# A change to a kernel

A Trainium2 kernel in raw Bass. Each change is traced through the code before it is run; then its result is given, and at the end why.

## The inputs

From the reference program:

~~~python
D_MODEL = 1024
BATCH = 1
SEQ = 512
DEPTH = 2
CHUNK = 64
Q_BLOCK = 128
D_MIX = D_MODEL
SSD_WIDTH = D_MIX // 2
SSD_HEAD_DIM = 64
SSD_HEADS = SSD_WIDTH // SSD_HEAD_DIM
SSD_GROUPS = 2
SSD_HPG = SSD_HEADS // SSD_GROUPS
SSD_STATE = 128
SSD_CONV = 4
SSD_CONV_DIM = SSD_WIDTH + 2 * SSD_GROUPS * SSD_STATE
SSD_IN = SSD_WIDTH + SSD_CONV_DIM + SSD_HEADS
FOX_WIDTH = D_MIX // 4
FOX_HEAD_DIM = 64
FOX_HEADS = FOX_WIDTH // FOX_HEAD_DIM
FOX_IN = 3 * FOX_WIDTH + FOX_HEADS
SCONV_WIDTH = D_MIX - SSD_WIDTH - FOX_WIDTH
SCONV_K = 3
SCONV_IN = 3 * SCONV_WIDTH
D_IN_PROJ = SSD_IN + FOX_IN + SCONV_IN
D_FF = 2816
ALPHA = (2 * DEPTH) ** 0.25
BETA = (8 * DEPTH) ** -0.25
LN_EPS = 1e-5
RMS_EPS = 1e-5
N_SUB = 3
_first_inputs = first_inputs
_narrow_inputs = first_inputs
GRID_W = 64
CTX_LEN = 256
N_MIXERS = 2
GQA_HEADS = 16
GQA_KV_HEADS = 4
GQA_GROUP = GQA_HEADS // GQA_KV_HEADS
GQA_HEAD_DIM = D_MODEL // GQA_HEADS
MLA_HEADS = 16
MLA_Q_RANK = (3 * D_MODEL) // 8
def setup_inputs(seed=0):
    out = dict(first_inputs(seed))
    for name, value in second_inputs(seed + 1).items():
        if name != "x":
            out[name + "_2"] = value
    return out
def setup_inputs(seed=0):
    import zlib
    import numpy as np
    out = dict(_drawn_inputs(seed))
    spreads = {}
    factors = {'fox_f_bias': 4.432,
     'ctx_2': 4.912,
     'gqa_q_norm_2': 8.0,
     'gqa_k_norm_2': 8.0,
     'mla_q_norm_2': 8.0,
     'mla_kv_norm_2': 8.0}
    for name, (base, spread) in spreads.items():
        noise = np.random.default_rng([zlib.crc32(name.encode()), seed]).standard_normal(out[name].shape)
        drawn = base * np.exp(spread * noise) if base else spread * noise
        out[name] = __import__('jax').numpy.asarray(drawn.astype(out[name].dtype))
    for name, factor in factors.items():
        out[name] = (out[name] * factor).astype(out[name].dtype)
    return out
~~~

## The kernel

This version passes the check below. Parts that the changes do not touch are left out, as marked.

~~~python
from contextlib import ExitStack
import concourse.bass as bass
from concourse import mybir
F32 = mybir.dt.float32
F32R = mybir.dt.float32r
ALU = mybir.AluOpType
ACT = mybir.ActivationFunctionType
AX_X = mybir.AxisListType.X
P = 128
D = 1024
DC = D // P
SEQ = 512
CTX = 256
KEYS = SEQ + CTX
HALF = 256
NT_OF = {"lat": SEQ, "ctx": CTX}
GROUPS = ((0, 1), (1, 2), (2, 4), (4, 6), (6, 8))
# ... lines 18 to 24 stand in the diff
RAW = 4
UNROLL = 4
ALPHA = float((2 * DEPTH) ** 0.25)
LN_EPS, RMS_EPS, NORM_EPS = 1e-5, 1e-5, 1e-6
SSD_H, SSD_P = 8, 64
FOX_H, HD = 4, 64
XBC, FQ, FK, Z, CG, XIN, BG = 0, 8, 10, 12, 16, 18, 20
NPROJ, NX = 22, 8
NEG = -1e30
GQA_KV = 4
HEADS = 16
ROPE = 32
QC, KVC = 3, 2
MOD = 24
ADA_UNITS = MOD // 2
DIRECT = (0, 4, 2, 6, 3)
IN_ORDER = (0, 4, 6, 2, 3)
EARLY = (1, 5, 7)
SUMS_BANK = {0: 6, 4: 6, 2: 4, 6: 4, 3: 5, 1: 7, 5: 7, 7: 7}
LOG1P = [1.0 / (2 * k + 1) for k in range(8)]
class Linear:
    def __init__(self, name, n, tpu, kc, evac, out=P, streams=("lat",), src="h", row=0, dst=None):
        self.name, self.n, self.tpu, self.kc, self.evac, self.out = name, n, tpu, kc, evac, out
        self.streams, self.src, self.row, self.dst = streams, src, row, dst
        self.ada = []
        self.width = tpu * kc * out
        self.tiles = row if row else tpu
        self.events = 1 if evac == "gateup" else self.tiles
        self.nbuf = 4 if row or (self.tiles >= 2 and len(streams) == 1) else 2
        self.norm = None
        self.extra = 0
        self.gate = {}
        self.halved = None
class Seg:
    def __init__(self, lo, hi, m, u0, a0, p0):
        self.lo, self.hi, self.m, self.u0, self.a0, self.p0 = lo, hi, m, u0, a0, p0
class Part:
    def __init__(self, st, c0, idx, nidx):
        self.st, self.c0, self.idx, self.nidx = st, c0, idx, nidx
        self.cs = slice(c0, c0 + HALF)
class Norm:
    def __init__(self, name, eps, m, streams=("lat",)):
# ... lines 67 to 72 stand in the diff
    def lin(*a, **k):
        s.append(("lin", Linear(*a, **k)))
    def norm(*a):
        s.append(("norm", Norm(*a)))
    def ffn(l, which):
        for g, nc in enumerate(FF_GROUPS):
# ... lines 79 to 85 stand in the diff
        lin(f"mix_x_{l}", NX // 2, 2, DC, "copy", dst="proj")
        lin(f"mix_dt_{l}", 1, 1, DC, "copy", out=SSD_H + FOX_H)
        lin(f"mix_v_{l}", 1, 1, DC, "rowcopy", out=FOX_H * HD, row=4, dst="vrow")
        lin(f"mix_p_{l}", (NPROJ - NX) // 2, 2, DC, "copy")
        s[-1][1].nbuf = 2
        lin(f"mix_out_{l}", DC // 2, 2, DC, "resid")
        norm(f"b1_{l}_1", LN_EPS, 3 * l + 2)
        ffn(l, 2)
        norm(f"b1_{l}_2", LN_EPS, 3 * l + 3)
    lin("gqa_q", DC // 2, 2, DC, "copy", streams=both, dst="q")
    lin("gqa_k", 1, 2, DC, "copy", streams=both, dst="k")
    lin("gqa_v", 1, 1, DC, "rowcopy", out=GQA_KV * HD, row=6, streams=both, dst="gv")
    s.append(("gqa",))
    lin("gqa_o", DC // 2, 2, DC, "resid", streams=both)
    norm("b2_0_0", NORM_EPS, 7, both)
    for g in range(FF2 // P // G2):
        lin(f"mlp_in_0_{g}", G2 // 2, 2, DC, "relu2", streams=both)
        lin(f"mlp_out_0_{g}", DC // 2, 2, G2, "resid", src="hid", streams=both)
    norm("b2_0_1", NORM_EPS, 8, both)
    lin("mla_ckv", 1, KVC, DC, "copy", streams=both, dst="ckv")
    lin("mla_kpe", 1, 1, DC, "copy", streams=both, dst="kpe")
    lin("mla_cq", QC, 1, DC, "copy", dst="cq")
    lin("mla_v", 2, 1, KVC, "rowcopy", out=512, row=6, streams=both, src="ckvn", dst="mv")
    lin("mla_qpe", 1, 4, QC, "copy", src="cqn", dst="qpe")
    lin("mla_q", 2, 4, QC, "copy", src="cqn", dst="mq")
    lin("mla_k", 1, 8, KVC, "copy", streams=both, src="ckvn", dst="mk")
    s.append(("mla",))
    lin("mla_o", DC // 2, 2, DC, "resid")
    norm("b2_1_0", NORM_EPS, 9)
    for g in range(FF2 // P // G2):
        lin(f"mlp_in_1_{g}", G2 // 2, 2, DC, "relu2")
        lin(f"mlp_out_1_{g}", DC // 2, 2, G2, "resid", src="hid")
    norm("b2_1_1", NORM_EPS, None)
    return s
def vectors(m):
    return 1 if m < 6 else 2
def ada_parts(m):
    return DC * vectors(m) - 1
def number(sched):
    units = tiles = events = 0
    ada = len(EARLY)
    parts = len(EARLY) * ada_parts(0)
    m, u0 = 0, len(DIRECT) + len(EARLY)
    unit_tiles = []
    last_bank = 0
# ... lines 131 to 133 left out
    for j, item in enumerate(sched):
# ... lines 135 to 142 left out
        if item[0] in ("norm", "ctx_in"):
# ... lines 144 to 147 left out
                for st in nm.streams:
                    side[st] ^= 1
            nm.side = dict(side)
            for st in nm.streams:
                for c0 in range(0, NT_OF[st], HALF):
                    nm.parts.append(Part(st, c0, n_parts, n_normed if item[0] == "norm" else None))
                    n_parts += 1
                    n_normed += item[0] == "norm"
    for item in sched:
        if item[0] in ("norm", "ctx_in"):
            item[1].asum = ada
            assert item[1].m is None or m > item[1].m, item[1].name
        if item[0] == "lin":
            ln = item[1]
            ln.g0, ln.t0, ln.e0 = units, tiles, events
            lo = 0
            while lo < ln.n and m < 10 and (ln.evac == "gateup" or ln.name == "ffn1_out_0_0" if m < 8 else
                                            ln.name.startswith("mlp")):
                hi = min(ln.n, lo + ADA_UNITS - u0)
                ln.ada.append(Seg(lo, hi, m, u0, ada, parts))
                u0, ada, parts = u0 + hi - lo, ada + hi - lo, parts + (hi - lo) * ada_parts(m)
                if u0 == ADA_UNITS:
                    m, u0 = m + 1, 0
                lo = hi
            ln.asum = ada
            ln.e_first = events - 1 if last_bank else events
            last_bank = (ln.row - 1) % 4 if ln.row else (ln.n * ln.tpu - 1) % ln.nbuf
            for i in range(ln.n):
                units += 1
                tiles += ln.tiles
                unit_tiles.append(tiles)
            events += ln.n * ln.events + ln.extra
    return unit_tiles
def steps(eng, lo, hi):
    full = (hi - lo) // UNROLL
    first = 0
    if full >= 2:
        with eng.Fori(0, full) as it:
            for u in range(UNROLL):
                yield it, u, it * UNROLL + (lo + u)
        first = full * UNROLL
    for i in range(first, hi - lo):
# ... lines 190 to 195 stand in the diff
def at(i, n=1):
    return bass.ds(i, n)
def param_table():
    cols, n = {}, 0
    def add(name, width):
        nonlocal n
        cols[name] = (n, width)
        n += width
    add("c1", DC)
    add("c2", 2 * DC)
    for m in range(10):
        add(f"ada_b_{m}", MOD)
    for name in ["in"] + [f"b1_{l}_{i}" for l in range(DEPTH) for i in range(3)] + \
            [f"b2_{l}_{i}" for l in range(DEPTH) for i in range(2)]:
        add(f"ln_g_{name}", DC)
        add(f"ln_b_{name}", DC)
    for l in range(DEPTH):
        add(f"conv_w_{l}", 8 * 4)
        add(f"conv_b_{l}", 8)
        add(f"ssd_d_{l}", 4)
        add(f"norm_g_{l}", 4)
        add(f"sconv_w_{l}", 2 * 3)
        add(f"dt_bias_{l}", SSD_H + FOX_H)
        add(f"a_log_{l}", SSD_H)
    add("q_norm", 1)
    add("k_norm", 1)
    add("mq_norm", QC)
    add("mkv_norm", KVC)
    return cols, n
def build(nc, t_in, out):
    sched = schedule()
# ... lines 227 to 235 stand in the diff
            for d in shape[1:]:
                size *= d
            used[name] = (offset, offset + size)
            assert offset + size <= arena_bytes, (name, offset + size)
            return nc.alloc_sbuf_tensor_at(name, shape, dt, offset=base + offset)
        def after(*names):
            return (max(used[n][1] for n in names) + 31) // 32 * 32
        def sem(name):
            return ctx.enter_context(nc.semaphore(name))
        x_lat = place("x_lat", [P, DC, SEQ], F32, 0)
        h_hi = place("h_hi", [P, DC, SEQ], F32R, after("x_lat"))
        h_lo = place("h_lo", [P, DC, SEQ], F32R, after("h_hi"))
        raw = place("raw", [P, RAW, SLOT], F32, after("h_lo"))
        w_hi = place("w_hi", [P, 2, SLOT], F32R, after("raw"))
        w_lo = place("w_lo", [P, 2, SLOT], F32R, after("w_hi"))
        par = place("par", [P, n_params], F32, after("w_lo"))
        ident = place("ident", [P, P], F32, after("par"))
        ones = place("ones", [P, P], F32, after("ident"))
        tri = place("tri", [P, P], F32, after("ones"))
        past = place("past", [P, 4, P], F32, after("tri"))
        negmask = place("negmask", [P, P], F32, after("past"))
        blocks = place("blocks", [P, P], F32, after("negmask"))
        swaps = place("swaps", [P, 2, P], F32, after("blocks"))
        c_act = place("c_act", [P, 3 * DC], F32, after("swaps"))
        mod_lat = place("mod_lat", [P, 2, MOD], F32, after("c_act"))
        mod_ctx = place("mod_ctx", [P, 2, MOD], F32, after("mod_lat"))
        aff_lat = place("aff_lat", [P, 2 * DC], F32, after("mod_ctx"))
        aff_ctx = place("aff_ctx", [P, 2 * DC], F32, after("aff_lat"))
        eps_t = place("eps_t", [P, 3], F32, after("aff_ctx"))
        nmax = place("nmax", [P, HEADS], F32, after("eps_t"))
        psumr = place("psumr", [P, HEADS], F32, after("nmax"))
        ctx0 = (after("psumr") + 63) // 64 * 64
        x_ctx = place("x_ctx", [P, DC, CTX], F32, ctx0)
        hc_hi = place("hc_hi", [P, DC, CTX], F32R, after("x_ctx"))
# ... lines 270 to 277 stand in the diff
        hidc_lo = place("hidc_lo", [P, G2, CTX], F32R, after("hidc_hi"))
        gate_t = place("gate_t", [P, 2, SEQ], F32, after("hid_lo"))
        val_t = place("val_t", [P, 2, SEQ], F32, after("gate_t"))
        relu_t = place("relu_t", [P, 2, KEYS], F32, after("hidc_lo"))
        ada_acc = place("ada_acc", [P, 2, 2, 2 * P], F32, after("val_t"))
        assert after("ada_acc") <= used["kept"][0] and after("relu_t") <= after("val_t")
        sq_a = {"lat": place("sq_a_lat", [P, DC, SEQ], F32, A)}
        sq_a["ctx"] = place("sq_a_ctx", [P, DC, CTX], F32, after("sq_a_lat"))
        sq_h = {"lat": place("sq_h_lat", [P, DC, SEQ], F32, used["h_lo"][0]),
                "ctx": place("sq_h_ctx", [P, DC, CTX], F32, used["hc_lo"][0])}
        slab = [place(f"slab_{i}", [P, SLOT], F32, ctx0 + 4 * SLOT * i if i < 3 else used["hid_lo"][0] + 4 * SLOT * (i - 3))
                for i in range(len(DIRECT))]
        assert after("slab_2") <= A and after("slab_4") <= used["hid_lo"][1]
        inv_d = place("inv_d", [P, P], F32, after("sq_a_lat"))
        assert after("inv_d") <= used["hid_lo"][0]
        x_sum, m0, ssum, rstd = {}, {}, {}, {}
        free = after("hid_lo")
        for st in ("lat", "ctx"):
            for n, d in (("x_sum", x_sum), ("m0", m0), ("ssum", ssum), ("rstd", rstd)):
                d[st] = place(f"{n}_{st}", [P, NT_OF[st]], F32, free)
                free = after(f"{n}_{st}")
        assert free <= used["kept"][0]
        lin_of = {item[1].name: item[1] for item in sched if item[0] == "lin"}
        n_halved = 0
        for before, item in zip(sched, sched[1:]):
            if before[0] in ("start", "norm") and item[0] == "lin" and len(item[1].streams) == 1 and item[1].tpu == 2:
                item[1].halved = n_halved
                n_halved += 1
        proj = place("proj", [P, NPROJ, SEQ], F32, A)
        vrow = place("vrow", [P, 4, FOX_H * HD], F32, after("proj"))
        xrow = place("xrow", [P, 4, SSD_H * SSD_P], F32, after("vrow"))
        brow = place("brow", [P, 4, 2 * P], F32, after("xrow"))
        dtcol = place("dtcol", [P, SEQ], F32, used["xrow"][0])
        sp = {n: place(f"sp_{n}", [P, 4, 12], F32, after("brow") + 192 * (i + 1))
              for i, n in enumerate(["v", "n", "e", "d", "z", "z2", "p", "dt"])}
        a_row = place("a_row", [P, 4, SSD_H], F32, after("sp_dt"))
        logf = place("logf", [P, 4, FOX_H], F32, after("a_row"))
        a_head = place("a_head", [P, SSD_H], F32, after("logf"))
        cacc = place("cacc", [P, 4, SEQ], F32, used["raw"][0] + 2 * 4 * SLOT)
        grow = place("grow", [P, 10 * P], F32R, after("cacc"))
        crow = place("crow", [P, SEQ], F32R, after("grow"))
        fqk_hi = place("fqk_hi", [P, 4, SEQ], F32R, used["cacc"][0])
# ... lines 320 to 334 left out
        assert after("heads_r") <= A
# ... lines 336 to 339 left out
        q_t = place("q_t", [P, DC, KEYS], F32, A)
# ... lines 341 to 373 left out
        mk = place("mk", [P, DC, KEYS], F32, A)
# ... lines 375 to 381 left out
        ksq = place("ksq", [P, KVC, KEYS], F32, A)
        csq = place("csq", [P, QC, SEQ], F32, after("ksq"))
        qpe = place("qpe", [P, 4, SEQ], F32, A)
# ... lines 385 to 389 left out
        assert after("mv_hi") <= A
# ... lines 391 to 412 left out
        ps = ctx.enter_context(nc.psum_tensor("ps", [P, 8, SEQ], F32))
# ... lines 414 to 420 left out
        NT = NT_OF
# ... lines 422 to 424 left out
        def operand(ln, st):
            if ln.src == "hid":
                return HID[st] if ln.name.startswith("mlp") else (hid_hi, hid_lo)
            if ln.name == "mla_o":
                return h_hi, my_lo
            if ln.src == "ckvn":
                return ckvn_hi[:, :, COL0[st]:COL0[st] + NT[st]], ckvn_lo[:, :, COL0[st]:COL0[st] + NT[st]]
            return {"h": H[st], "cqn": (cqn_hi, cqn_lo)}[ln.src]
# ... lines 433 to 437 left out
        def dest(ln, st, i):
            c0, n = COL0[st], NT[st]
            return {"proj": lambda: proj[:, at(i), :], "q": lambda: q_t[:, at(i), c0:c0 + n],
                    "k": lambda: k_t[:, at(i), c0:c0 + n]}[ln.dst]()
        def row_dest(ln, unit, t):
            return {"vrow": lambda: vrow[:, t, :], "gv": lambda: gv[:, t, :]}[ln.dst]()
        def squares_of(norm, st):
            return (sq_h if norm.prev and norm.prev.src == "hid" else sq_a)[st]
        def last_bank(ln, part):
            if part.st == "ctx":
                return 3
            if len(ln.streams) == 1 and ln.norm.next and len(ln.norm.next.streams) > 1:
                return 0 if part.c0 else 1
            return 2 if part.c0 else tile_bank(ln, DC - 1, "lat") if len(ln.streams) > 1 else 3
        def tile_bank(ln, tile, st):
            return tile % ln.nbuf + (2 if st == "ctx" else 0)
# ... lines 454 to 483 left out
        s_tile = sem("tile_ready")
# ... lines 485 to 488 left out
        s_evac = sem("tile_evacuated")
# ... lines 490 to 609 left out
        class Mixer:
            def __init__(self, l):
                self.l = l
                self.x, self.dt, self.v, self.p, self.out = (lin_of[f"mix_{n}_{l}"] for n in ("x", "dt", "v", "p", "out"))
# ... lines 614 to 626 left out
        class Attention:
# ... lines 628 to 643 left out
            def out(self, i, half):
                s, st, q0, _, _ = self.units[i]
# ... lines 646 to 674 left out
        CUSTOM = tuple(lin_of[f"mix_{n}_{l}"] for l in range(DEPTH) for n in ("dt", "v")) + (lk, lv, lkpe, lcq, lmv, lqpe, lmq, lmk)
# ... lines 676 to 679 left out
        class Walk:
            def __init__(self):
                self.mixer = 0
                self.hid = 0
# ... lines 684 to 721 left out
        def _(eng):
# ... lines 723 to 829 left out
        def _(eng):
# ... lines 831 to 843 left out
            const(eng.affine_select(out=ident[:, :], in_=ident[:, :], compare_op=ALU.not_equal, fill=1.0, base=0,
                                    pattern=[[-1, P]], channel_multiplier=1))
            const(eng.affine_select(out=tri[:, :], in_=ones[:, :], compare_op=ALU.is_ge, fill=0.0, base=0,
                                    pattern=[[1, P]], channel_multiplier=-1))
            const(eng.affine_select(out=past[:, 3, :], in_=past[:, 3, :], compare_op=ALU.is_gt, fill=0.0, base=0,
                                    pattern=[[-1, P]], channel_multiplier=1))
            const(eng.affine_select(out=negmask[:, :], in_=negmask[:, :], compare_op=ALU.is_ge, fill=NEG, base=0,
# ... lines 851 to 878 left out
            def modulated(norm):
                eng.wait_ge(s_vec, w.vec + (7 if norm.name else 3) * len(norm.streams))
                for part in norm.parts:
                    x, h32 = X[part.st], sq_h[part.st]
                    g, b, _, _ = affine(norm, part.st)
# ... lines 884 to 888 left out
            def next_x(norm, parts=None):
                for part in parts or norm.parts:
                    x = X[part.st]
                    for k in range(DC):
                        eng.wait_ge(s_nhi, DC * part.idx + k + 1)
                        eng.wait_ge(s_n32, DC * part.idx + k + 1)
                        if norm.name:
                            _, _, g, b = affine(norm, part.st)
# ... lines 897 to 916 left out
            def gqa_rope(norm):
# ... lines 918 to 921 left out
                def by_cosine(j):
                    x, _ = job(j)
# ... lines 924 to 940 left out
                for step, first in ((1, 0), (-1, HD - 1)):
                    eng.wait_ge(g_tab, n[0])
                    table(eng.affine_select(out=gsel[0:HEADS, :], in_=gsel[0:HEADS, :], compare_op=ALU.is_ge, fill=0.0,
                                            base=first, pattern=[[step, DC * P]], channel_multiplier=-step * HD))
# ... lines 945 to 1042 left out
        def _(eng):
# ... lines 1044 to 1065 left out
            def round_half(ln, h):
                slot, c = ln.g0 % 2, weight_half(ln, h)
                if h == 0:
                    eng.wait_ge(s_tile, ln.t0 + ln.tiles)
# ... lines 1070 to 1090 left out
            def gate_of(ln, i, pos):
                eng.wait_ge(s_tile, i * 2 + (ln.t0 + 2))
                eng.activation(gate_t[:, pos % 2, 0:SEQ], ps[:, tile_bank(ln, 2 * pos, "lat"), :], ACT.Silu)\
                   .then_inc(s_gate, 1)
            def gated(ln, i, pos):
                eng.wait_ge(s_evac, i + (ln.e0 + 1))
                eng.activation(hid_hi[:, at(i), :], val_t[:, pos % 2, 0:SEQ].unsqueeze(1), ACT.Copy)\
# ... lines 1098 to 1103 left out
            def evacuate(ln, i, it, pos):
# ... lines 1105 to 1107 left out
                elif ln.evac == "relu2":
                    for q in range(2):
                        eng.wait_ge(s_tile, i * 2 + (ln.t0 + q + 1))
                        eng.wait_ge(s_hid, i * 2 + (w.hid + q - 1))
                        for st in ln.streams:
                            a = eng.activation(relu_t[:, q, COL0[st]:COL0[st] + NT[st]],
                                               ps[:, tile_bank(ln, 2 * pos + q, st), 0:NT[st]], ACT.Relu)
# ... lines 1115 to 1121 left out
            def rectified(ln, i, pos, q):
                eng.wait_ge(s_tile, i * 2 + (ln.t0 + q + 1))
                eng.wait_ge(s_hid, i * 2 + (w.hid + q - 1))
                for st in ln.streams:
                    a = eng.activation(relu_t[:, q, COL0[st]:COL0[st] + NT[st]],
                                       ps[:, tile_bank(ln, 2 * pos + q, st), 0:NT[st]], ACT.Relu)
# ... lines 1128 to 1134 left out
            def both_streams(ln, following):
                relu = ln.evac == "relu2"
                for i in range(2, ln.n + 2):
# ... lines 1138 to 1141 left out
                    if i < ln.n:
                        eng.wait_ge(s_tile, (i - 1) * ln.tiles + ln.t0)
# ... lines 1144 to 1148 left out
                if relu:
                    w.hid += ln.n * ln.events
            def linear(ln, following):
# ... lines 1152 to 1156 left out
                for lo, hi, _ in runs(ln, 2, lag + (ln.halved is not None), ln.n):
                    for it, u, i in steps(eng, lo, hi):
                        eng.wait_ge(s_tile, (i - 2) * ln.tiles + (ln.t0 + ln.tiles))
# ... lines 1160 to 1162 left out
                if ln.evac in ("gateup", "relu2"):
                    w.hid += ln.n * ln.events
# ... lines 1165 to 1201 left out
            def modulated(norm, part, k0, k1):
                x, hi = X[part.st], H[part.st][0]
                g, b, _, _ = affine(norm, part.st)
# ... lines 1205 to 1233 left out
            def start(norm):
                g, b, _, _ = affine(norm, "lat")
# ... lines 1236 to 1252 left out
            def linear_then_norm(ln):
                norm = ln.norm
                for i in range(2, ln.n):
                    eng.wait_ge(s_tile, ln.t0 + (i - 1) * ln.tiles)
# ... lines 1257 to 1274 left out
            def mixer(mx):
                M, l, lp = w.mixer, mx.l, mx.p
                c0 = 24 * M
# ... lines 1278 to 1286 left out
                def silu(pr):
                    eng.wait_ge(m_conv, c0 + 6 * (pr + 1))
# ... lines 1289 to 1353 left out
                src = {}
                for t in range(4):
                    src[t] = (proj[:, t, :], m_rn, 6 * M + 3 * (t // 2) + 2 + t % 2)
                for t in range(2):
                    src[4 + t] = (proj[:, FQ + t, :], m_fy, 16 * M + 8 * (t + 1))
                    src[6 + t] = (proj[:, BG + t, :], s_evac, lp.e0 + NTILE - 1 + t)
                def rounded(t):
                    eng.wait_ge(src[t][1], src[t][2])
                    eng.activation(y_hi[:, t, :] if t < 4 else h_hi[:, t, :], src[t][0], ACT.Copy).then_inc(s_hhi, 1)
# ... lines 1363 to 1406 left out
            def gqa_projections():
                def square(j):
                    x, _ = job(j)
# ... lines 1410 to 1427 left out
            def mla_projections():
# ... lines 1429 to 1431 left out
                def root(n, c0, width, chunks):
                    eng.wait_ge(l_ms, n)
                    eng.activation(rcol[:, c0:c0 + width], ps[:, 6, c0:c0 + width], ACT.Sqrt, scale=1.0 / (chunks * P),
# ... lines 1435 to 1445 left out
                for t in range(KVC):
                    eng.wait_ge(s_tile, lkv.t0 + t + 1)
                    for st in lkv.streams:
                        c = slice(COL0[st], COL0[st] + NT[st])
                        a = rounded_and_squared(ckvn_hi[:, t, c], ksq[:, t, c], tile_bank(lkv, t, st), NT[st],
# ... lines 1451 to 1613 left out
        def _(eng):
# ... lines 1615 to 1656 left out
            def linear(ln, before, norm, before_it, first_only=False):
                def chunk_ready(n_st, k):
# ... lines 1659 to 1661 left out
                    elif ln.src == "hid":
                        eng.wait_ge(s_hid, w.hid - ln.kc + k + 1)
# ... lines 1664 to 1670 left out
                def after_norm(norm, before_it, closing):
# ... lines 1672 to 1675 left out
                    def pair(u, p, k, qs=(0, 1)):
                        for q in qs:
                            mm = part_mm(u, q, p, k, tile_bank(ln, u * ln.tpu + q, p.st))
# ... lines 1679 to 1706 left out
                def third_tile(q):
# ... lines 1708 to 1713 left out
                    else:
                        eng.wait_ge(s_gate, w.hid + q + 1)
                def main(u, i, first=False, third=False):
# ... lines 1717 to 1739 left out
                                    chunk_ready(ln.streams.index(st), k)
                                mm = passes(ps[:, t % 4, 0:ln.out], hi[:, k, xs], lo[:, k, xs], w_hi[:, slot, ws],
                                            w_lo[:, slot, ws], k == 0, k == ln.kc - 1)
                            mm.then_inc(s_tile, 1)
                    else:
                        for q in range(ln.tpu):
                            tile = u * ln.tpu + q
                            if first and q:
                                eng.wait_ge(s_evac, ln.e0)
                            if third:
                                if q:
                                    third_tile(q)
                            elif ln.evac != "gateup" and not (first and q < ln.nbuf):
                                eng.wait_ge(s_evac, i * ln.tpu + (ln.e0 + q - ln.nbuf + 1))
                            for st in ln.streams:
                                for k in range(ln.kc):
                                    hi, lo = chunk(ln, st, k)
                                    ws = slice((q * ln.kc + k) * P, (q * ln.kc + k + 1) * P)
                                    if first and q == 0:
                                        chunk_ready(ln.streams.index(st), k)
                                    mm = passes(ps[:, tile_bank(ln, tile, st), 0:NT[st]], w_hi[:, slot, ws],
                                                w_lo[:, slot, ws], hi, lo, k == 0, k == ln.kc - 1)
                            mm.then_inc(s_tile, 1)
                def then_norm(norm, done):
                    for m in range(ln.tpu * done, DC - 1):
                        u, q = divmod(m, ln.tpu)
                        if q == 0:
                            eng.wait_ge(s_wlo, ln.g0 + u + 1)
                        eng.wait_ge(s_evac, ln.e0 + m - ln.nbuf + 1)
                        for st in ln.streams:
                            for k in range(ln.kc):
                                hi, lo = chunk(ln, st, k)
                                ws = slice((q * ln.kc + k) * P, (q * ln.kc + k + 1) * P)
                                slot = (ln.g0 + u) % 2
                                mm = passes(ps[:, tile_bank(ln, m, st), 0:NT[st]], w_hi[:, slot, ws], w_lo[:, slot, ws],
                                            hi, lo, k == 0, k == ln.kc - 1)
                        mm.then_inc(s_tile, 1)
                        if m == 4:
                            first_mean(norm)
                    u, q = divmod(DC - 1, ln.tpu)
                    if q == 0:
                        eng.wait_ge(s_wlo, ln.g0 + u + 1)
                    eng.wait_ge(s_evac, ln.e0 + DC - ln.nbuf)
                    for j, part in enumerate(norm.parts):
                        if part.c0:
                            eng.wait_ge(s_evac, tile_evac(norm, DC - 2))
                        for k in range(ln.kc):
                            if j == 1 and k == 2:
                                close(norm, j - 1)
                            mm = part_mm(u, q, part, k, last_bank(ln, part))
                        mm.then_inc(s_tile if j + 1 == len(norm.parts) else s_last, 1)
                        if j < 2:
                            totals_begun(norm, j)
                    if not norm.next:
                        close(norm, len(norm.parts) - 1)
                def ada(seg, pos, i):
                    if seg:
                        a = seg.a0 - seg.lo
                        ada_sums(seg.m, i + (seg.u0 - seg.lo), i + a, (a + pos) % 2)
                def ada_of(ln, u):
                    for lo, hi, seg in runs(ln, 0, u, u + 1):
                        ada(seg, u, u)
                done = 1
                if ln.g0 == 0:
                    done = 2
                elif norm:
                    done = after_norm(norm, before_it, list(range(1, len(norm.parts))))
                else:
                    main(0, 0, first=True)
                if first_only:
                    return
                if before and before.ada:
                    ada_of(before, before.n - 2)
                    if ln.n > 1:
                        main(1, 1)
                        done = 2
                    ada_of(before, before.n - 1)
                if ln.norm:
                    then_norm(ln.norm, done)
                else:
                    if ln.halved is not None:
                        main(2, 2, third=True)
                        ada_of(ln, 0)
                        done = 3
                    for lo, hi, seg in runs(ln, 2, done, ln.n):
                        for it, u, i in steps(eng, lo, hi):
                            main(lo + u, i)
                            if ln.g0 == 0 and lo + u == 7:
                                eng.wait_ge(s_late, 1)
                            ada(seg, lo + u - 2, i - 2)
                if ln.evac in ("gateup", "relu2"):
                    w.hid += ln.n * ln.events
# ... lines 1832 to 2054 left out
            def swap(x, b, which):
                eng.matmul(ps[:, b, :], swaps[:, which, :], x, start=True, stop=True).then_inc(r_sw, 1)
            def gqa_projections():
                def tile(ln, u, q):
# ... lines 2059 to 2062 left out
                    for st in ln.streams:
                        hi, lo = operand(ln, st)
                        for k in range(DC):
                            ws = slice((q * DC + k) * P, (q * DC + k + 1) * P)
                            mm = passes(ps[:, tile_bank(ln, j, st), 0:NT[st]], w_hi[:, slot, ws], w_lo[:, slot, ws],
# ... lines 2068 to 2079 left out
                def swap_and_square(j):
                    x, _ = job(j)
# ... lines 2082 to 2124 left out
            def mla_projections():
# ... lines 2126 to 2147 left out
                def sums(sq, chunks, blocks, c0):
                    for b in range(blocks):
                        for t in range(chunks):
                            mm = eng.matmul(ps[:, 6, c0 + b:c0 + b + 1], sq[:, t, b * P:(b + 1) * P], ones[:, 0:1],
# ... lines 2152 to 2207 left out
            def attention(kind):
# ... lines 2209 to 2220 left out
                def scores(i, t):
                    if i >= n:
                        return
                    s, _, q0, kb0, nkb = a.units[i]
# ... lines 2225 to 2259 left out
                def outputs(i, b):
                    if b >= a.banks(i):
                        return
                    s, _, _, kb0, nkb = a.units[i]
# ... lines 2264 to 2344 left out
        def _(eng):
# ... lines 2346 to 2388 left out
            def gated(ln, i, pos):
                h = w.hid
# ... lines 2391 to 2393 left out
                eng.tensor_tensor(val_t[:, pos % 2, 0:SEQ], ps[:, tile_bank(ln, 2 * pos + 1, "lat"), :],
                                  gate_t[:, pos % 2, 0:SEQ], ALU.mult).then_inc(s_evac, 1)
            def gated_split(ln, i, pos):
                eng.wait_ge(s_hidhi, i + (w.hid + 1))
                eng.tensor_tensor(hid_lo[:, at(i), :], val_t[:, pos % 2, 0:SEQ].unsqueeze(1),
                                  hid_hi[:, at(i), :].bitcast(F32), ALU.subtract).then_inc(s_hid, 1)
            def tile_out(ln, i, pos, q):
                m = i * ln.tpu + q
                eng.wait_ge(s_tile, m + (ln.t0 + 1))
                for st in ln.streams:
                    tile = ps[:, tile_bank(ln, pos * ln.tpu + q, st), 0:NT[st]].unsqueeze(1)
# ... lines 2405 to 2439 left out
            def evacuate(ln, i, it, pos):
# ... lines 2441 to 2443 left out
                elif ln.evac == "relu2":
                    h = w.hid
# ... lines 2446 to 2477 left out
            def squared(ln, i, q):
                eng.wait_ge(s_gate, i * 2 + (w.hid + q + 1))
# ... lines 2480 to 2483 left out
            def split_hidden(ln, i, q):
                eng.wait_ge(s_hidhi, i * 2 + (w.hid + q + 1))
# ... lines 2486 to 2518 left out
            def linear(ln, following, parts_behind=0):
                lag = min(2, ln.n)
                eng.wait_ge(s_evac, ln.e0)
                if ln.evac == "resid":
# ... lines 2523 to 2538 left out
                if ln.evac in ("gateup", "relu2"):
                    w.hid += ln.n * ln.events
# ... lines 2541 to 2591 left out
            def last_tile(ln, j):
# ... lines 2593 to 2600 left out
                eng.scalar_tensor_tensor(x, ps[:, last_bank(ln, part), part.cs],
# ... lines 2602 to 2674 left out
            def linear_then_norm(ln):
# ... lines 2676 to 2678 left out
                def tile(m):
# ... lines 2680 to 2682 left out
                    for st in ln.streams:
                        x = X[st][:, m, :]
                        a = eng.scalar_tensor_tensor(x, ps[:, tile_bank(ln, m, st), 0:NT[st]],
# ... lines 2686 to 2779 left out
            def mixer(mx):
# ... lines 2781 to 2847 left out
                def tile(j):
                    src = ps[:, j % 2, :]
                    eng.wait_ge(s_tile, lp.t0 + j + 1)
                    if j < 2:
                        a = eng.tensor_scalar(proj[:, FQ + j, :], src, HD ** -0.5, None, ALU.mult)
                    elif j < XIN - NX:
                        a = eng.tensor_copy(proj[:, NX + j, :], src)
                    elif j < BG - NX:
                        c = proj[:, CG + j - (XIN - NX), :]
                        eng.wait_ge(s_evac, lp.e0 + CG - NX + j - (XIN - NX) + 1)
                        a = eng.tensor_tensor(c, src, c, ALU.mult)
                    else:
                        eng.wait_ge(m_sc, NSC * M + 3 * (j - (BG - NX) + 1))
                        a = eng.tensor_tensor(proj[:, NX + j, :], src, proj[:, XIN + j - (BG - NX), :], ALU.mult)
# ... lines 2862 to 2963 left out
                def split(t):
                    src = proj[:, (XBC + t if t < 4 else FQ + t - 4 if t < 6 else BG + t - 6), :]
                    hi, lo = (y_hi, y_lo) if t < 4 else (h_hi, h_lo)
                    eng.wait_ge(s_hhi, w.h_chunks + t + 1)
                    eng.tensor_tensor(lo[:, t, :], src, hi[:, t, :].bitcast(F32), ALU.subtract).then_inc(s_hlo, 1)
# ... lines 2969 to 3021 left out
            def gqa_projections():
                def rotated(j):
                    x, _ = job(j)
# ... lines 3025 to 3047 left out
                for j in range(NJ):
                    x, _ = job(j)
                    eng.wait_ge(s_tile, lq.t0 + j + 1)
                    for st in lq.streams:
                        c = eng.tensor_copy(x[:, COL0[st]:COL0[st] + NT[st]], ps[:, tile_bank(lq, j, st), 0:NT[st]])
# ... lines 3053 to 3084 left out
            def mla_projections():
# ... lines 3086 to 3088 left out
                def inverse(n, c0, width):
                    eng.wait_ge(l_sd, n)
                    eng.reciprocal(rcol[:, c0:c0 + width], rcol[:, c0:c0 + width]).then_inc(l_rc, 1)
# ... lines 3092 to 3113 left out
                for t in range(KVC):
                    eng.wait_ge(l_sq, t + 1)
                    for st in lkv.streams:
                        c = slice(COL0[st], COL0[st] + NT[st])
                        a = remainder(ckvn_hi[:, t, c], ckvn_lo[:, t, c], tile_bank(lkv, t, st), pc("mkv_norm", t))
# ... lines 3119 to 3267 left out
                    if item[1].norm:
                        linear_then_norm(item[1])
                    elif item[1] is lq:
                        gqa_projections()
                    elif item[1] is lkv:
                        mla_projections()
                    elif item[1].name.startswith("mix_x"):
                        mixer(MIX[w.mixer])
                    elif not item[1].name.startswith("mix_") and item[1] not in CUSTOM:
                        lat_only = item[1].streams == ("lat",)
                        linear(item[1], following_of(j), int(lat_only and sched[j - 1][0] == "ctx_in"))
                elif item[0] == "gqa":
                    attention("gqa")
                elif item[0] == "mla":
                    attention("mla")
def kernel(**inputs):
    import numpy as np
    import concourse.bacc as bacc
    from concourse.bass_utils import run_bass_kernel_spmd as run
    a = {k: np.asarray(v) for k, v in inputs.items()}
    t = {}
    def tiles(w, kc, per):
        n = w.shape[1] // P
        return np.ascontiguousarray(w.reshape(kc, P, n // per, per, P).transpose(2, 1, 3, 0, 4)
                                    .reshape(n // per, P, per * kc * P))
    def rows(w, kc, n):
        m = w.shape[1] // n
        return np.ascontiguousarray(w.reshape(kc, P, n, m).transpose(2, 1, 0, 3).reshape(n, P, kc * m))
    def cols_of(v):
        return np.asarray(v).reshape(-1, P).T
    t["xT"] = np.ascontiguousarray(a["x"][0].T)
    t["ctxT"] = np.ascontiguousarray(a["ctx_2"][0].T)
    for l in range(DEPTH):
        for s in range(3):
            t[f"ada_{3 * l + s}"] = tiles(a["ada_w"][l][:, s * 3 * D:(s + 1) * 3 * D], DC, 2)
        for s in range(2):
            t[f"ada_{6 + 2 * l + s}"] = tiles(a["w_ada_2"][l][:, s * 3 * D:(s + 1) * 3 * D], DC, 2)
        for which in (1, 2):
            w_in, w_out = a[f"ffn{which}_w_in"][l], a[f"ffn{which}_w_out"][l]
            c0 = 0
            for g, nc_ in enumerate(FF_GROUPS):
                part = slice(c0 * P, (c0 + nc_) * P)
# ... lines 3310 to 3316 stand in the diff
        t[f"mix_x_{l}"] = tiles(xbc, DC, 2)
        t[f"mix_p_{l}"] = tiles(np.concatenate([q, k, z, cg, xin, bg], axis=1), DC, 2)
        t[f"mix_v_{l}"] = rows(v, DC, 1)
        t[f"mix_dt_{l}"] = rows(np.concatenate([dt, f], axis=1), DC, 1)
        t[f"mix_out_{l}"] = tiles(a["mix_w_out"][l], DC, 2)
        n2 = FF2 // P // G2
        for g in range(n2):
            part = slice(g * G2 * P, (g + 1) * G2 * P)
            t[f"mlp_in_{l}_{g}"] = tiles(a["mlp_w1_2"][l][:, part], DC, 2)
            t[f"mlp_out_{l}_{g}"] = tiles(a["mlp_w2_2"][l][part], G2, 2)
    order = [h for j in range(DC) for h in (8 * (j // 4) + j % 4, 8 * (j // 4) + 4 + j % 4)]
    wq, wk, wv = np.split(a["gqa_w_qkv_2"][0], [HEADS * HD, (HEADS + GQA_KV) * HD], axis=1)
    t["gqa_q"] = tiles(wq.reshape(D, HEADS, HD)[:, order].reshape(D, D), DC, 2)
    t["gqa_k"] = tiles(wk, DC, 2)
    t["gqa_v"] = rows(wv, DC, 1)
    t["gqa_o"] = tiles(a["gqa_w_o_2"][0].reshape(HEADS, HD, D)[order].reshape(D, D), DC, 2)
    wc, wckv, wkpe = np.split(a["mla_w_in_2"][0], [QC * P, (QC + KVC) * P], axis=1)
    t["mla_cq"] = tiles(wc, DC, 1)
    t["mla_ckv"] = tiles(wckv, DC, KVC)
    t["mla_kpe"] = tiles(np.concatenate([wkpe] * 4, axis=1), DC, 1)
    uq = a["mla_w_uq_2"][0].reshape(QC * P, HEADS, HD + ROPE)
    t["mla_q"] = tiles(uq[:, :, :HD].reshape(QC * P, D), QC, 4)
    t["mla_qpe"] = tiles(uq[:, :, HD:].reshape(QC * P, HEADS * ROPE), QC, 4)
    ukv = a["mla_w_ukv_2"][0].reshape(KVC * P, HEADS, 2 * HD)
    t["mla_k"] = tiles(ukv[:, :, :HD].reshape(KVC * P, D), KVC, 8)
    t["mla_v"] = rows(ukv[:, :, HD:].reshape(KVC * P, D), KVC, 2)
    t["mla_o"] = tiles(a["mla_w_o_2"][0], DC, 2)
    def rope(dim):
        axis, quarter = dim // 2, dim // 4
        freq = np.float32(10000.0) ** (-np.arange(0, axis, 2, dtype=np.float32) / np.float32(axis))
        d = np.arange(P) % dim
        tok = np.arange(SEQ)
        pos = np.where((d // axis == 0)[:, None], tok // 64, tok % 64).astype(np.float32)
        ang = (pos * freq[d % quarter][:, None].astype(np.float32)).astype(np.float32)
        sign = np.where((d % axis) < quarter, -1.0, 1.0).astype(np.float32)[:, None]
        swap = np.zeros((P, P), np.float32)
        swap[np.arange(P) ^ quarter, np.arange(P)] = 1.0
        return np.stack([np.cos(ang), np.sin(ang) * sign], axis=1).astype(np.float32), swap
    t["rope_gqa"], swap16 = rope(HD)
    t["rope_mla"], swap8 = rope(ROPE)
    t["swaps"] = np.ascontiguousarray(np.stack([swap16, swap8], axis=1))
    cols, n = param_table()
    par = np.zeros((P, n), np.float32)
    def put(name, v):
        c0, width = cols[name]
        par[:, c0:c0 + width] = np.asarray(v).reshape(P, width)
    put("c1", cols_of(a["c"][0]))
    put("c2", np.stack([cols_of(a["c_2"][0]), cols_of(a["c_ctx_2"])], axis=2))
    put("ln_g_in", cols_of(a["ln_in_g"]))
    put("ln_b_in", cols_of(a["ln_in_b"]))
    for l in range(DEPTH):
        for s in range(3):
            put(f"ada_b_{3 * l + s}", cols_of(a["ada_b"][l][s * 3 * D:(s + 1) * 3 * D]))
            put(f"ln_g_b1_{l}_{s}", cols_of(a["ln_g"][l, s]))
            put(f"ln_b_b1_{l}_{s}", cols_of(a["ln_b"][l, s]))
        for s in range(2):
            put(f"ada_b_{6 + 2 * l + s}", cols_of(a["b_ada_2"][l][s * 3 * D:(s + 1) * 3 * D]))
            put(f"ln_g_b2_{l}_{s}", cols_of(a["ln_g_2"][l, s]))
            put(f"ln_b_b2_{l}_{s}", cols_of(a["ln_b_2"][l, s]))
        put(f"conv_w_{l}", a["ssd_conv_w"][l].reshape(4, 8, P).transpose(2, 1, 0))
        put(f"conv_b_{l}", cols_of(a["ssd_conv_b"][l]))
        put(f"ssd_d_{l}", cols_of(np.repeat(a["ssd_d"][l], SSD_P)))
        put(f"norm_g_{l}", cols_of(a["ssd_norm_g"][l]))
        put(f"sconv_w_{l}", a["sconv_w"][l].reshape(3, 2, P).transpose(2, 1, 0))
        put(f"dt_bias_{l}", np.broadcast_to(np.concatenate([a["ssd_dt_bias"][l], a["fox_f_bias"][l]]), (P, 12)))
        put(f"a_log_{l}", np.broadcast_to(a["ssd_a_log"][l], (P, SSD_H)))
    put("q_norm", np.tile(a["gqa_q_norm_2"][0], 2))
    put("k_norm", np.tile(a["gqa_k_norm_2"][0], 2))
# ... lines 3385 to 3391 stand in the diff
    r = run(nc, [t], core_ids=[0])
    return np.ascontiguousarray(r.results[0]["outT"].T).reshape(1, SEQ, D)
~~~

## The check

Each version is built for the chip and then run in the instruction-level simulator with its race detector on. The run must end, and the outputs must be finite and agree with the reference within bounds. A version can fail by a data race, a semaphore race, a deadlock, NaN or inf, wrong values, a read of memory that it has not written, or a refusal by the build. The simulator fills memory that was never written with NaN and refuses most reads of bytes that still belong to an earlier tile. The race detector takes semaphore waits and drains, with what follows from them, as order. Queue order serves between TensorE's matmuls and transposes, except in the row-tile case below; on another engine it does not order a compute instruction's write after an earlier compute instruction's read, whatever the distance. It also counts as data races, when nothing orders them, two engines on one PSUM bank and 32-partition quadrant, reads included; two matmuls from different row tiles of one tiling mode into one bank and quadrant; and two Pool instructions in which different Q7 cores both read or both write the same 16 partitions, the cores being counted from each operand's start partition. A wait on an engine's compute instruction covers its earlier compute instructions. Most reads of SBUF or PSUM bytes last written under another tensor's name are refused, padding included.

## Change 1, to the kernel above

~~~diff
--- before.py
+++ after.py
@@ -18,7 +18,7 @@
 GROUP_OF = (0, 1, 2, 2, 3, 3, 4, 4)
 DEPTH = 2
 FF = 2816
-FF_GROUPS = (12, 10)
+FF_GROUPS = (14, 8)
 FF2 = 4096
 G2 = 8
 SLOT = 2048
@@ -67,6 +67,8 @@
         self.name, self.eps, self.m, self.streams = name, eps, m, streams
         self.prev = self.next = None
         self.parts, self.side = [], {}
+def out_tiles(g):
+    return 2 if g + 1 == len(FF_GROUPS) else 1
 def schedule():
     both = ("lat", "ctx")
     s = [("start", Norm("in", LN_EPS, 0))]
@@ -79,7 +81,8 @@
             lin(f"ffn{which}_in_{l}_{g}", nc, 2, DC, "gateup")
             if (l, which, g) == (1, 2, 1):
                 s.append(("ctx_in", Norm(None, None, 6, ("ctx",))))
-            lin(f"ffn{which}_out_{l}_{g}", DC, 1, nc, "resid", src="hid")
+            per = out_tiles(g)
+            lin(f"ffn{which}_out_{l}_{g}", DC // per, per, nc, "resid", src="hid")
     for l in range(DEPTH):
         ffn(l, 1)
         norm(f"b1_{l}_0", LN_EPS, 3 * l + 1)
@@ -190,6 +193,8 @@
         yield i // UNROLL, i % UNROLL, lo + i
 def runs(ln, shift, lo, hi):
     cuts = {lo, hi} | {c + shift for seg in ln.ada for c in (seg.lo, seg.hi) if lo < c + shift < hi}
+    if ln.g0 == 0 and lo < 10 < hi:
+        cuts.add(10)
     cuts = sorted(cuts)
     for a, b in zip(cuts, cuts[1:]):
         yield a, b, next((seg for seg in ln.ada if seg.lo + shift <= a < seg.hi + shift), None)
@@ -227,9 +232,9 @@
     unit_tiles = number(sched)
     cols, n_params = param_table()
     with ExitStack() as ctx:
-        arena_bytes = 212800
+        arena_bytes = 220992
         arena = ctx.enter_context(nc.sbuf_tensor("arena", [P, arena_bytes // 4], F32))
-        base = 16512
+        base = 8320
         used = {}
         def place(name, shape, dt, offset):
             size = 4
@@ -270,8 +275,8 @@
         hc_lo = place("hc_lo", [P, DC, CTX], F32R, after("hc_hi"))
         kept = place("kept", [P, 2 * MOD], F32, arena_bytes - 8 * MOD)
         A = after("hc_lo")
-        hid_hi = place("hid_hi", [P, 12, SEQ], F32R, A)
-        hid_lo = place("hid_lo", [P, 12, SEQ], F32R, after("hid_hi"))
+        hid_hi = place("hid_hi", [P, FF_GROUPS[0], SEQ], F32R, A)
+        hid_lo = place("hid_lo", [P, FF_GROUPS[0], SEQ], F32R, after("hid_hi"))
         hid2_hi = place("hid2_hi", [P, G2, SEQ], F32R, A)
         hid2_lo = place("hid2_lo", [P, G2, SEQ], F32R, after("hid2_hi"))
         hidc_hi = place("hidc_hi", [P, G2, CTX], F32R, after("hid2_lo"))
@@ -3310,7 +3315,7 @@
                 gate, up = w_in[:, :FF][:, part], w_in[:, FF:][:, part]
                 both = np.stack([gate.reshape(D, nc_, P), up.reshape(D, nc_, P)], axis=2).reshape(D, 2 * nc_ * P)
                 t[f"ffn{which}_in_{l}_{g}"] = tiles(both, DC, 2)
-                t[f"ffn{which}_out_{l}_{g}"] = tiles(w_out[part], nc_, 1)
+                t[f"ffn{which}_out_{l}_{g}"] = tiles(w_out[part], nc_, out_tiles(g))
                 c0 += nc_
         w = a["mix_w_in"][l]
         z, xbc, dt, q, k, v, f, bg, cg, xin = np.split(w, np.cumsum([512, 1024, 8, 256, 256, 256, 4, 256, 256]), axis=1)
@@ -3385,7 +3390,7 @@
     put("mq_norm", cols_of(a["mla_q_norm_2"][0]))
     put("mkv_norm", cols_of(a["mla_kv_norm_2"][0]))
     t["params"] = par
-    nc = bacc.Bacc("TRN2", target_bir_lowering=False, num_devices=1)
+    nc = bacc.Bacc("TRN2", target_bir_lowering=False, num_devices=1, dynamic_dma_scratch_size=8192)
     t_in = {k: nc.dram_tensor(k, v.shape, F32, kind="ExternalInput").ap() for k, v in t.items()}
     out = nc.dram_tensor("outT", (D, SEQ), F32, kind="ExternalOutput").ap()
     build(nc, t_in, out)
~~~

### Trace

1. The hunks in order.
- `FF_GROUPS = (14, 8)`: chunk counts of each FFN group, hence unit counts of `ffn*_in` and `kc` of `ffn*_out`.
- `out_tiles(g)`: 1 for group 0, 2 for group 1.
- `lin(f"ffn{which}_out_{l}_{g}", DC // per, per, nc, ...)`: group 1 becomes 4 units of 2 tiles, so `nbuf`, banks and `s_tile`/`s_evac` counts change.
- `runs`: an extra cut at 10 for the first linear.
- Arena 212800 to 220992, base 16512 to 8320.
- `hid_hi`, `hid_lo`: 12 to 14 chunks.
- Host packing of `ffn*_out` with `out_tiles(g)`.
- `dynamic_dma_scratch_size=8192`.

2. Shapes. 14 + 8 = 22 = 2816 / 128. Group 0 out has width 1 * 14 * 128 = 1792, within `SLOT` 2048. Group 1 out has 2 * 8 * 128 = 2048, exactly a slot. `tiles(w_out[part], nc_, 2)` gives per unit [P, per, kc, P], and the matmul slice `(q * ln.kc + k) * P` reads that order. The host and kernel agree.

3. Space, in bytes. Base plus arena: 8320 + 220992 = 229312; before 16512 + 212800 = 229312. Both are under 224 KiB = 229376. Base is scratch + 128 in both cases (16384 + 128, 8192 + 128).
The front: x_lat, h_hi, h_lo to 49152; raw to 81920; w_hi, w_lo to 114688. Parameters: 8 + 16 + 240 + 176 + 148 + 7 = 595, ending 117068. The constants after rounding end at 123488, `ctx0` = 123520, then 8192 three times gives A = 148096.
`hid_hi` is A..A+28672, `hid_lo` to A+57344, `gate_t` to A+61440, `val_t` to A+65536, `ada_acc` to A+69632 = 217728. `kept` starts at 220992 - 192 = 220800. The assert holds.

4. The other asserts. `relu_t`: A+49152 to A+55296, at most `after("val_t")`. The eight statistics buffers start at A+57344 and take 4 * 2048 + 4 * 1024 = 12288, ending A+69632, under `kept`. `slab_4` ends at A+28672+16384 = A+45056, inside `hid_lo`. `inv_d` ends at A+16896, under `hid_lo`. All close.

5. New aliases. `relu_t` formerly lay on `x_sum_lat` and its neighbours; now it lies in `hid_lo`, which the mlp phase does not use (`HID[st]` for names starting with mlp). Mixer temporaries do not move: `brow` A+57344..A+61440, then `sp_*`, `a_row`, `logf`, `a_head` up to about A+63.4K. They now share bytes with `ssum_lat` (A+61440..A+63488) and `val_t`. Could a mixer write meet an old read of `ssum_lat`? The preceding norm's statistics feed `h`, and `sp_*` values follow projections from `h`; the next statistics follow `mix_out`, which consumes the mixer result. That data chain gives order for those. The exact writer and wait of `a_head` are left out, so this stays a small open risk. Attention buffers near A+57344 are also in left-out lines.

6. Modulation schedule. `number` starts with m = 0, u0 = 8. ffn1_in_0_0 gives segments (0,4) for m 0 and (4,14) for m 1; ffn1_out_0_0 gives (0,2) for m 1 and (2,8) for m 2; ffn1_in_0_1 takes 8 more, ending m 3, u 2, as before (12 + 8 + 10 = 14 + 8 + 8 = 30).
Each later FFN adds 22: offsets 60, 82, then ffn2_in_1_0 takes 14 and ends exactly at 96, m = 8. The norm asserts need m > 1, 2, 3, 4, 5, 6: values 3, 3, 5, 6, 6, 8. `ctx_in` needs m > 6 and has 8.

7. ffn2_in_1_1 now has an empty `ada` (formerly two units). TensorE tests `if before and before.ada`; for `ffn2_out_1_1`, which follows `ctx_in`, the deferred sums are skipped and `done` stays 1; `then_norm` begins at m = 2. `runs` yields `None` for a missing segment and `ada(seg, ...)` tests it. Closed for the printed engines; the fold on the other engines is left out.

Could an earlier overwrite of `mod_lat` by m + 2 hurt a gate? In ffn1_0, out_0_0 now adds m 2 units 0..5 instead of 0..3; gate units are 8..11. In ffn2_0 the first group ends at m 4, u 4. No new gate loss appears at the printed level.

8. The first linear's loop. TensorE runs `runs(ln, 2, 2, 14)`: segment cut 6, new cut 10, so 2..6, 6..10, 10..14, each of length 4. `steps` needs `full >= 2`, so all are straight code. `lo + u == 7` is met once, at unit 7, where `s_late` is awaited. Without the cut 6..14 would loop. Positions `lo + u` keep the parity of `i` (10 and 10), so bank `2 * pos % 4` and `gate_t[:, pos % 2]` agree. ACT starts at 3: 3..6, 6..10, 10..14, again correct in parity.
A middle case, ffn2_in_0_0: cuts 2, 12, 14; 2..12 loops eight units and leaves units 10 and 11 with `lo + u` = 2, 3, same parity and bank.
Last, ffn1_in_1_0: segments (0,12), (12,14); main 2..14 is three full turns, and `ada_of(before, 12)` and 13 find the second segment.

9. Banks of the new group 1 out. `tiles` = 2, one stream, so `nbuf` = 4 instead of 2. Preceding gateup has 16 tiles, last bank 15 % 4 = 3, so `e_first` = events - 1. In `main(0, 0, first=True)` q = 0 writes bank 0; the wait ahead of it is in left-out lines, `e_first` being the evident value. q = 1 executes `eng.wait_ge(s_evac, ln.e0)`, so all gateup evacuations are over before bank 1.
`main(1, 1)` writes banks 2, 3; its waits e0 - 1 and e0 are already covered. `then_norm(norm, 2)`: m = 4 waits e0 + 1 (tile 0 out of bank 0), m = 5 waits e0 + 2, m = 6 waits e0 + 3. With `done` = 1 it starts at m = 2. Both include m == 4, so `first_mean` is issued.

10. Last tile. `divmod(7, 2)` = (3, 1), q is 1, and unit 3's `s_wlo` wait was made at m = 6. `s_evac >= e0 + 4` frees bank 3 from tile 3. Part 0 uses bank 3, part 1 uses bank 2, which tile 6 held; `if part.c0: eng.wait_ge(s_evac, tile_evac(norm, DC - 2))` orders that. The geometry is that of `mix_out` (4 units, 2 tiles, kc 8). VectorE reads `tile_bank(ln, m, st)` and `last_bank(ln, part)`, the same functions.

11. Interleaving. Deferred modulation sums now fall after tiles 0 and 1 and after tiles 2 and 3, rather than after single tiles. Could VectorE and TensorE wait in a circle? With four banks TensorE needs no evacuation of these tiles before tile 4, so it issues both sums regardless. No cycle follows. The modulation sums already coexist with gateup tiles on banks 0..3, so `nbuf` 4 adds no bank clash.

12. Hidden chunks. `chunk_ready` waits `w.hid - ln.kc + k + 1`; `w.hid` grew by n * events = 14 or 8, equal to `kc`. Chunk 13 is inside the 14-chunk buffers. DMA scratch of 8192 matters only to descriptors written by Pool; whether Pool issues many DMAs is left out. The Trainium skill's "Debugging Trainium Hangs" page names overflow of that carveout as a hang cause, so it is a residual risk.

13. Weighing. Space, packing, segment counts, loop cuts and banks all agree. The riskiest new access is the two-tile last group writing bank 2 for the second half of tile 7, closed by the wait on `tile_evac(norm, DC - 2)`. Residual risks include the `ssum_lat` alias with mixer scalars and the left-out handling of an empty `ada` before a norm linear. The forecast is a pass.

Verdict before the run: it passes the check (chance of passing: 75 in 100).

### Result

The version failed with a data race.

~~~text
PsumBankConflict: PSUM bank conflict (core 0): PE WRITE(ps) and the earlier DVE READ(ps) both use PSUM bank 1, partitions 0-31, and nothing orders them: the earlier instruction is DVE instruction #2158 and engine PE is only synchronized with DVE instructions through #2154.
Prior Instruction I-33405 : DVE TensorScalarPtr wait:S[tile_ready]>=308 out=[dt.float32@x_lat_49_set+2560:[[4096, 128], [1, 512]]] in=[dt.float32@ps_set+512:[[4096, 128], [1, 512]], dt.float32@mod_lat_64_set+21:[[48, 128], [1, 1]], dt.float32@x_lat_49_set+2560:[[4096, 128], [1, 512]]] op0=AluOpType.mult reverse0=False op1=AluOpType.add reverse1=False apply_transpose=False is_tensor_scalar_addr=False is_scalar_tensor_tensor=True is_tensor_tensor_scan=False negate_second_output=False  update:S[tile_evacuated]++1
Current Instruction I-17381 :  PE Matmult wait:S[tile_evacuated]>=227 out=[dt.float32@ps_set+512:[[4096, 128], [1, 256]]] in=[dt.float32r@hid_hi_75_set:[[7168, 128], [1, 256]], dt.float32r@w_lo_54_set+3072:[[4096, 128], [1, 128]]] start_tensor_calc=True stop_tensor_calc=False tile_size=(128, 128) tile_position=(0, 0) 
~~~

## Trying a fix

TensorE writes 256 columns of bank 1 from `hid_hi` chunk 0 and `w_lo+3072`, which is slot 1, q = 1, k = 0 at `kc` 8: the first half of tile 7. VectorE's earlier read of bank 1 updates `x_lat+2560`, chunk 5, after `tile_ready>=308`. `ffn2_out_1_1` has `t0` = 302, so that is tile 5. This linear alone has one stream before the two-stream `gqa_q`, so `last_bank` gives banks 1 and 0, where step 10 took 3 and 2. The new two-tile units make `nbuf` 4, and `ln.e0 + DC - ln.nbuf` falls from `e0 + 6` to `e0 + 4` (likely the 227), covering tile 3 only. The repair must wait for tile 5. Waiting here keeps four buffers and leaves `gqa_q` its context banks 2 and 3. The second half is covered by `tile_evac(norm, DC - 2)`.

~~~diff
--- before.py
+++ after.py
@@ -1785,5 +1785,6 @@
                     if q == 0:
                         eng.wait_ge(s_wlo, ln.g0 + u + 1)
-                    eng.wait_ge(s_evac, ln.e0 + DC - ln.nbuf)
+                    own_bank = last_bank(ln, norm.parts[0]) == tile_bank(ln, DC - 1, "lat")
+                    eng.wait_ge(s_evac, ln.e0 + DC - (ln.nbuf if own_bank else 2))
                     for j, part in enumerate(norm.parts):
                         if part.c0:
~~~

For `ffn2_out_1_1`, bank 1 differs from tile 7's own bank 3, so the wait becomes `e0 + 6` and covers tile 5's evacuation. Every other norm linear keeps its count. VectorE evacuates tile 5 from work already issued, and `first_mean` comes before, so no circle follows. Tile 6's bank 2 is free before `gqa_q` writes it. What remains is later code hidden by this stop: the attention buffers beside the moved places, and the smaller scratch. Chance of passing: 83 in 100.

The patched version passed the check.

The run confirms that `e0 + 6` orders the first half of tile 7, and that the later code passes; the patched version was not run on a chip. The patch cures the fault. It restores the count from before the change at this one wait of this one linear. `nbuf` stays 4 wherever the change made it 4, this linear included, and the overlap given up is unsafe. The try's statements that VectorE evacuates tile 5 from work already issued, that `tile_evac(norm, DC - 2)` covers the second half, and that bank 2 is free before `gqa_q` writes it rest partly on left-out lines; for them the passing run is the evidence. "covering tile 3 only" is false: `e0 + 4` covers tiles 0 to 3. No other printed place needs it.

## Why change 1 failed

The deciding rule is in the Trainium skill's "PSUM — Partial Sum Buffer" page and in the check: two engines need order per bank and quadrant. Before the change `nbuf` was 2 for `ffn2_out_1_1`, so the same line waited for `e0 + 6`, which covers tile 5, the tile that last held bank 1. With `nbuf` 4, tile 5 is still the last holder of bank 1, but the wait stops at tile 3.

By that page a chip is harmed too: an overlap raises `PSUM_COLLISION` and corrupts reads, and the matmul may also overwrite the first 256 columns of tile 5 before they are added to `x_lat`.

The trace in hindsight. Step 10 went wrong: "Part 0 uses bank 3, part 1 uses bank 2", and "The geometry is that of `mix_out`". It never tried the branch `len(ln.norm.next.streams) > 1`. The printed schedule puts `norm(f"b1_{l}_2", ...)` for l = 1 just before `gqa_q` with two streams, so `ffn2_out_1_1` takes that branch; `mix_out` never does. Step 10 had the wait right at e0 + 4, but matched it only with bank 3 and tile 3.

Step 13 repeats the error when it says that the banks agree and names the second half of tile 7 on bank 2 as the riskiest new access. The wait on `tile_evac(norm, DC - 2)` does close the second half, on bank 2 or bank 0; the open access was the first half. Step 5's `ssum_lat` alias and step 12's smaller scratch stood as risks; the patched version keeps both, and it passed. The byte sums in steps 3 and 4 and the segment counts in step 6 recount correctly.

Step 8 has the cut points right but not TensorE's start: its three linears follow a `start` or `norm` item, so `halved` is set, `main(2, 2, third=True)` runs first and `runs` begins at 3. The first linear is then 3..6, 6..10, 10..14; `ffn2_in_0_0` loops units 3 to 10 and leaves unit 11 before the cut at 12; `ffn1_in_1_0` makes two full turns and leaves three units. The parities and the single wait at unit 7 still hold, so this slip did not cause the failure.

To carry over. When a change raises a linear's bank count, evaluate every return of the function that picks the last tile's bank, for each norm in the schedule, and compare the wait with the tile that last held that bank.
